# Start-up rework: conditioning vector, early adaLN shift and scale, x loading, and reordering of the first FFN1 iteration

A Trainium2 kernel in raw Bass, reviewed for correctness before it was run.

## The reference

~~~python
import jax, jax.numpy as jnp
from jax import lax
import numpy as np
D_MODEL = 1024
BATCH = 1
SEQ = 1024
DEPTH = 1
HEAD_DIM = 64
N_Q_HEADS = 8
N_KV_HEADS = 2
Q_PER_KV = N_Q_HEADS // N_KV_HEADS
ATTN_WIDTH = N_Q_HEADS * HEAD_DIM
KV_WIDTH = N_KV_HEADS * HEAD_DIM
WINDOW = 128
BLOCK = 128
ROPE_THETA = 500000.0
ROT_DIM = HEAD_DIM // 4
POOL_WINDOWS = (2, 4, 8, 16)
N_POOL_GROUPS = len(POOL_WINDOWS)
POOL_WIDTH = D_MODEL - ATTN_WIDTH
POOL_GROUP_WIDTH = POOL_WIDTH // N_POOL_GROUPS
MIX_WIDTH = ATTN_WIDTH + POOL_WIDTH
IN_PROJ_WIDTH = ATTN_WIDTH + 2 * KV_WIDTH + POOL_WIDTH
D_FF = 2816
FFN_RESIDUAL_WEIGHT = 0.5
LN_EPS = 1e-5
DEEPNORM_ALPHA = (2.0 * DEPTH) ** 0.25
DEEPNORM_BETA = (8.0 * DEPTH) ** -0.25
N_SUBLAYERS = 3
ADA_WIDTH = 3 * N_SUBLAYERS * D_MODEL
NEG_INF = -1e30
kernel_name = "hymba_swa_sink_multiscale_pool_macaron_deepnorm_adaln"
def layer_norm(x, g, b):
    xf = x.astype(jnp.float32)
    mu = jnp.mean(xf, axis=-1, keepdims=True)
    var = jnp.mean(jnp.square(xf - mu), axis=-1, keepdims=True)
    y = (xf - mu) * lax.rsqrt(var + LN_EPS)
    return (y * g.astype(jnp.float32) + b.astype(jnp.float32)).astype(x.dtype)
def modulate(h, shift, scale):
    return h * (1.0 + scale[:, None, :]) + shift[:, None, :]
def swiglu(u, w1, w3, w2):
    return (jax.nn.silu(u @ w1) * (u @ w3)) @ w2
def partial_rope(t):
    s = t.shape[1]
    inv_freq = ROPE_THETA ** (-jnp.arange(0, ROT_DIM, 2, dtype=jnp.float32) / ROT_DIM)
    ang = jnp.arange(s, dtype=jnp.float32)[:, None] * inv_freq[None, :]
    cos = jnp.cos(ang)[None, :, None, :]
    sin = jnp.sin(ang)[None, :, None, :]
    tr = t[..., :ROT_DIM].astype(jnp.float32)
    t1, t2 = tr[..., :ROT_DIM // 2], tr[..., ROT_DIM // 2:]
    rot = jnp.concatenate([t1 * cos - t2 * sin, t2 * cos + t1 * sin], axis=-1).astype(t.dtype)
    return jnp.concatenate([rot, t[..., ROT_DIM:]], axis=-1)
def sliding_window_attention(q, k, v, sinks):
    b, s = q.shape[0], q.shape[1]
    nb = s // BLOCK
    qb = q.reshape(b, nb, BLOCK, N_KV_HEADS, Q_PER_KV, HEAD_DIM)
    def band(t):
        tb = t.reshape(b, nb, BLOCK, N_KV_HEADS, HEAD_DIM)
        prev = jnp.pad(tb, ((0, 0), (1, 0), (0, 0), (0, 0), (0, 0)))[:, :-1]
        return jnp.concatenate([prev, tb], axis=2)
    kb, vb = band(k), band(v)
    scores = jnp.einsum('bnqhgd,bnkhd->bnhgqk', qb, kb).astype(jnp.float32) * (HEAD_DIM ** -0.5)
    blk = jnp.arange(nb)[:, None, None]
    qpos = blk * BLOCK + jnp.arange(BLOCK)[None, :, None]
    kpos = (blk - 1) * BLOCK + jnp.arange(2 * BLOCK)[None, None, :]
    rel = qpos - kpos
    valid = (rel >= 0) & (rel < WINDOW) & (kpos >= 0)
    scores = jnp.where(valid[None, :, None, None], scores, NEG_INF)
    sink = sinks.astype(jnp.float32).reshape(N_KV_HEADS, Q_PER_KV)[None, None, :, :, None, None]
    sink = jnp.broadcast_to(sink, scores.shape[:-1] + (1,))
    probs = jax.nn.softmax(jnp.concatenate([scores, sink], axis=-1), axis=-1)[..., :-1]
    out = jnp.einsum('bnhgqk,bnkhd->bnqhgd', probs.astype(v.dtype), vb)
    return out.reshape(b, s, N_Q_HEADS * HEAD_DIM)
def multiscale_pool(p, w_pool, pool_scale):
    b, s, _ = p.shape
    pf = p.astype(jnp.float32)
    cs = jnp.pad(jnp.cumsum(pf, axis=1), ((0, 0), (1, 0), (0, 0)))
    t = jnp.arange(s)
    means = []
    for g, w in enumerate(POOL_WINDOWS):
        sl = slice(g * POOL_GROUP_WIDTH, (g + 1) * POOL_GROUP_WIDTH)
        start = jnp.maximum(t + 1 - w, 0)
        window_sum = cs[:, t + 1, sl] - cs[:, start, sl]
        count = (t + 1 - start).astype(jnp.float32)
        means.append(window_sum / count[None, :, None])
    pooled = jnp.stack(means, axis=2)
    diff = (pooled - pf.reshape(b, s, N_POOL_GROUPS, POOL_GROUP_WIDTH)).astype(p.dtype)
    mixed = jnp.einsum('bsgc,gcd->bsgd', diff, w_pool).reshape(b, s, POOL_WIDTH)
    return mixed * pool_scale
def setup_inputs(seed: int = 0) -> dict:
    key = jax.random.key(seed)
    ks = jax.random.split(key, 24)
    L, D = DEPTH, D_MODEL
    def nrm(k, shape, scale):
        return jax.random.normal(k, shape, jnp.float32) * scale
    v_cols = jnp.ones((IN_PROJ_WIDTH,), jnp.float32).at[
        ATTN_WIDTH + KV_WIDTH:ATTN_WIDTH + 2 * KV_WIDTH].set(DEEPNORM_BETA)
    return {
        "x": nrm(ks[0], (BATCH, SEQ, D), 1.0),
        "c": nrm(ks[1], (BATCH, D), 1.0),
        "w_ada": nrm(ks[2], (L, D, ADA_WIDTH), 0.1 * D ** -0.5),
        "b_ada": nrm(ks[3], (L, ADA_WIDTH), 0.01),
        "ffn1_w1": nrm(ks[4], (L, D, D_FF), D ** -0.5),
        "ffn1_w3": nrm(ks[5], (L, D, D_FF), D ** -0.5),
        "ffn1_w2": nrm(ks[6], (L, D_FF, D), DEEPNORM_BETA * D_FF ** -0.5),
        "ln1_g": 1.0 + nrm(ks[7], (L, D), 0.05),
        "ln1_b": nrm(ks[8], (L, D), 0.05),
        "w_in": nrm(ks[9], (L, D, IN_PROJ_WIDTH), D ** -0.5) * v_cols,
        "b_in": nrm(ks[10], (L, IN_PROJ_WIDTH), 0.01),
        "attn_sinks": nrm(ks[11], (L, N_Q_HEADS), 0.5),
        "w_pool": nrm(ks[12], (L, N_POOL_GROUPS, POOL_GROUP_WIDTH, POOL_GROUP_WIDTH), POOL_GROUP_WIDTH ** -0.5),
        "pool_scale": 1.0 + nrm(ks[13], (L, POOL_WIDTH), 0.1),
        "w_out": nrm(ks[14], (L, MIX_WIDTH, D), DEEPNORM_BETA * MIX_WIDTH ** -0.5),
        "b_out": nrm(ks[15], (L, D), 0.01),
        "ln2_g": 1.0 + nrm(ks[16], (L, D), 0.05),
        "ln2_b": nrm(ks[17], (L, D), 0.05),
        "ffn2_w1": nrm(ks[18], (L, D, D_FF), D ** -0.5),
        "ffn2_w3": nrm(ks[19], (L, D, D_FF), D ** -0.5),
        "ffn2_w2": nrm(ks[20], (L, D_FF, D), DEEPNORM_BETA * D_FF ** -0.5),
        "ln3_g": 1.0 + nrm(ks[21], (L, D), 0.05),
        "ln3_b": nrm(ks[22], (L, D), 0.05),
    }
def reference(x, c, w_ada, b_ada, ffn1_w1, ffn1_w3, ffn1_w2, ln1_g, ln1_b,
              w_in, b_in, attn_sinks, w_pool, pool_scale, w_out, b_out, ln2_g, ln2_b,
              ffn2_w1, ffn2_w3, ffn2_w2, ln3_g, ln3_b):
    b, s, _ = x.shape
    h = x
    c_act = jax.nn.silu(c)
    for l in range(DEPTH):
        mods = (c_act @ w_ada[l] + b_ada[l]).astype(h.dtype)
        (sh1, sc1, gt1, sh2, sc2, gt2, sh3, sc3, gt3) = jnp.split(mods, 3 * N_SUBLAYERS, axis=-1)
        u = modulate(h, sh1, sc1)
        f = swiglu(u, ffn1_w1[l], ffn1_w3[l], ffn1_w2[l])
        h = layer_norm(DEEPNORM_ALPHA * h + FFN_RESIDUAL_WEIGHT * (1.0 + gt1[:, None, :]) * f,
                       ln1_g[l], ln1_b[l])
        u = modulate(h, sh2, sc2)
        z = u @ w_in[l] + b_in[l]
        q = z[..., :ATTN_WIDTH].reshape(b, s, N_Q_HEADS, HEAD_DIM)
        k = z[..., ATTN_WIDTH:ATTN_WIDTH + KV_WIDTH].reshape(b, s, N_KV_HEADS, HEAD_DIM)
        v = z[..., ATTN_WIDTH + KV_WIDTH:ATTN_WIDTH + 2 * KV_WIDTH].reshape(b, s, N_KV_HEADS, HEAD_DIM)
        p = z[..., ATTN_WIDTH + 2 * KV_WIDTH:]
        a = sliding_window_attention(partial_rope(q), partial_rope(k), v, attn_sinks[l])
        m = multiscale_pool(p, w_pool[l], pool_scale[l])
        y = jnp.concatenate([a, m], axis=-1) @ w_out[l] + b_out[l]
        h = layer_norm(DEEPNORM_ALPHA * h + (1.0 + gt2[:, None, :]) * y, ln2_g[l], ln2_b[l])
        u = modulate(h, sh3, sc3)
        f = swiglu(u, ffn2_w1[l], ffn2_w3[l], ffn2_w2[l])
        h = layer_norm(DEEPNORM_ALPHA * h + FFN_RESIDUAL_WEIGHT * (1.0 + gt3[:, None, :]) * f,
                       ln3_g[l], ln3_b[l])
    return h
_drawn_inputs = setup_inputs
def setup_inputs(seed=0):
    import zlib
    import numpy as np
    out = dict(_drawn_inputs(seed))
    spreads = {}
    factors = {'b_ada': 8.0, 'b_in': 21.408, 'attn_sinks': 30.059, 'b_out': 7.036}
    for name, (base, spread) in spreads.items():
        noise = np.random.default_rng([zlib.crc32(name.encode()), seed]).standard_normal(out[name].shape)
        drawn = base * np.exp(spread * noise) if base else spread * noise
        out[name] = __import__('jax').numpy.asarray(drawn.astype(out[name].dtype))
    for name, factor in factors.items():
        out[name] = (out[name] * factor).astype(out[name].dtype)
    return out
~~~

## The kernel before

This version passed the check below.

Parts that the change does not touch are left out, as marked.

~~~python
import concourse.bass as bass
from concourse import mybir
from contextlib import ExitStack
P = 128
D = 1024
S = 1024
H = 512
KC = D // P
FF = 2816
ITER = FF // (2 * P)
HEAD = 64
NH = 8
WIN = (2, 4, 8, 16)
PAD = 16
ALPHA = 2.0 ** 0.25
EPS = 1e-5
NVEC = 9
IN_W = 1280
IN_PAIRS = 5
OUT_PAIRS = 4
PAIR0 = (0, 2 * ITER + 2 * IN_PAIRS + 2 * OUT_PAIRS)
MIX0 = 2 * ITER
ADA_EARLY = 2
ADA_UNITS = NVEC - ADA_EARLY
V_BADA, V_LN, V_BOUT, V_BIN, V_PS, V_C = 0, 72, 120, 128, 138, 142
NV = 150
C_A, C_B, C_AG, C_AB, C_GATE, C_N = 0, 8, 16, 24, 32, 40
Q, K, V, PL = "q", "k", "v", "p"
Z_ORDER = ([(K, 0), (V, 0), (Q, 0), (Q, 1), (Q, 2), (Q, 3), (PL, 0), (PL, 1), (PL, 2), (PL, 3)],
           [(K, 0), (V, 0), (PL, 0), (PL, 1), (PL, 2), (PL, 3), (Q, 0), (Q, 1), (Q, 2), (Q, 3)])
Z_COL = {Q: 0, K: 4, V: 5, PL: 6}
Z_DMAS = {Q: 2, K: 1, V: 1, PL: 1}
NZ = 10
OUT0 = 2 * NZ
OUT_DMAS = 3
def pair_dmas(n):
    if n < MIX0 or n >= PAIR0[1]:
        return 2
    m = 2 * (n - MIX0)
    if m < OUT0:
        return sum(Z_DMAS[Z_ORDER[m // NZ][m % NZ + j][0]] for j in range(2))
    return 2 * OUT_DMAS
def raw_count(n):
    return 16 * sum(pair_dmas(x) for x in range(n % 2, n + 1, 2))
def above(eng, sem, n):
    if not isinstance(n, int) or n > 0:
        eng.wait_ge(sem, n)
def layer(nc, t, o_out):
    f32, f32r, u32 = mybir.dt.float32, mybir.dt.float32r, mybir.dt.uint32
    ALU, ACT, AX = mybir.AluOpType, mybir.ActivationFunctionType, mybir.AxisListType
    cur = [(nc.sbuf_base + 31) // 32 * 32]
    def at(name, shape, dtype, offset=None):
        size = 4
        for x in shape[1:]:
# ... lines 55 to 78 left out
    rstd = small[:, 8:12]
    row_max, neg_max, sink_sh, sink_exp = (small[:, 12 + 4 * i:16 + 4 * i] for i in range(4))
    row_sum, denom, recip = (small[:, 28 + 4 * i:32 + 4 * i] for i in range(3))
    sinks, neg_sinks = small[:, 40:48], small[:, 48:56]
    over = cur[0]
    g_hi = at("g_hi", [P, 2, 2, H], f32r)
    g_lo = at("g_lo", [P, 2, 2, H], f32r)
    w2_hi = at("w2_hi", [P, 2, D], f32r)
    w2_lo = at("w2_lo", [P, 2, D], f32r)
    w2_raw = at("w2_raw", [P, 2, D], f32)
    assert cur[0] <= nc.sbuf_usable_end, (cur[0], nc.sbuf_usable_end)
    x_nat = at("x_nat", [P, S // P, D], f32, over)
    ada_sb = [at(f"ada{v}", [P, KC, D], f32, u_at + v * KC * S * 4) for v in range(ADA_EARLY)]
    x_u32 = at("x_u32", [P, 2, H], f32, over + 4096)
    vec_rows = [at(f"vec_rows{r}", [P, P], f32, cur[0] - 8192 + 512 * r) for r in range(2)]
    ffn_end = cur[0]
    cur[0] = over
    q_sb = at("q_sb", [P, 4, H], f32)
    k_sb = at("k_sb", [P, S], f32)
    v_sb = at("v_sb", [P, S // P, P], f32)
    v_tr = at("v_tr", [P, H], f32)
    rope = at("rope", [P, 2, H], f32)
    probs = at("probs", [P, 4, P], f32)
    pt = at("pt", [P, 2, 4, P], f32)
    pool_in = at("pool_in", [P, 4, PAD + H], f32)
    w_pool = at("w_pool", [P, 4, P], f32)
    own_mask = at("own_mask", [P, P], f32)
    own_t = at("own_t", [P, 2, P], f32)
    inv_cnt = at("inv_cnt", [P, 4, PAD], f32)
    assert cur[0] <= nc.sbuf_usable_end, (cur[0], nc.sbuf_usable_end)
    ctx = ExitStack()
    with ctx:
        ps = ctx.enter_context(nc.psum_tensor("ps", [P, 8, H], f32))
        def sem(name):
            return ctx.enter_context(nc.semaphore(name))
        vec_in, x_in0, x_in1 = sem("vec_in"), sem("x_in0"), sem("x_in1")
        ada_in = [sem(f"ada_in{i}") for i in range(8)]
        const_ok, small_ok = sem("const_ok"), sem("small_ok")
        vec_t, vec_ok, cact_ok = sem("vec_t"), sem("vec_ok"), sem("cact_ok")
        mod0_ps, mod_ok, coef_ok = sem("mod0_ps"), sem("mod_ok"), sem("coef_ok")
        x_tr = sem("x_tr")
        raw_in = [sem("raw_in0"), sem("raw_in1")]
        wh_ok, wl_ok = sem("wh_ok"), sem("wl_ok")
        w2_in, w2h_ok, w2l_ok = sem("w2_in"), sem("w2h_ok"), sem("w2l_ok")
        ab_done, silu_ok, g_ok, gh_ok, gl_ok = (sem(n) for n in ("ab_done", "silu_ok", "g_ok", "gh_ok", "gl_ok"))
        f_done, f_used = sem("f_done"), sem("f_used")
        ada_tile = [sem("ada_tile0"), sem("ada_tile1")]
        ada_acc, ada_red = sem("ada_acc"), sem("ada_red")
        ln_sum, ln_mean, ln_cent, ln_sq, sq_used = (sem(n) for n in ("ln_sum", "ln_mean", "ln_cent", "ln_sq", "sq_used"))
        ln_var, ln_veps, ln_rstd, ln_diag, ln_bc, ln_t = (sem(n) for n in ("ln_var", "ln_veps", "ln_rstd", "ln_diag", "ln_bc", "ln_t"))
        u32_ok, uh_ok, ul_ok, acc_ok = (sem(n) for n in ("u32_ok", "uh_ok", "ul_ok", "acc_ok"))
        z_done, z_used, o_used = sem("z_done"), sem("z_used"), sem("o_used")
# ... lines 131 to 149 left out
        def load_ffn_pair(sp, f, i, j):
            for a, w in enumerate((w1[f], w3[f])):
                src = w.rearrange("(k p) n -> p k n", p=P)[:, :, bass.ds(i * (2 * P) + j * P, P)]
                sp.dma_start(w_raw[j][:, a], src).then_inc(raw_in[j], 16)
        def load_w2(sp, f, i):
            src = w2[f].rearrange("(m j p) n -> m p j n", p=P, j=2)[bass.ds(i, 1)]
            sp.dma_start(w2_raw[:, :, :], src.rearrange("m p j n -> (m p) j n")).then_inc(w2_in, 16)
        def load_mix_pair(sp, n):
            for j in range(2):
                m = 2 * (n - MIX0) + j
                dst = w_raw[n % 2][:, j]
                if m < OUT0:
                    kind, c = Z_ORDER[m // NZ][m % NZ]
                    src = t["w_in"].rearrange("(k p) n -> p k n", p=P)
                    if kind == Q:
                        for a in range(2):
                            col = (4 * a + c) * HEAD
                            sp.dma_start(dst[:, :, a * HEAD:(a + 1) * HEAD], src[:, :, col:col + HEAD]).then_inc(raw_in[n % 2], 16)
                    else:
                        col = (Z_COL[kind] + c) * P
                        sp.dma_start(dst, src[:, :, col:col + P]).then_inc(raw_in[n % 2], 16)
                else:
                    col = (m - OUT0) % KC * P
                    wo = t["w_out"][:, col:col + P]
                    for a in range(2):
                        src = wo[a * 4 * HEAD:(a + 1) * 4 * HEAD].rearrange("(c d) n -> d c n", d=HEAD)
                        sp.dma_start(dst[a * HEAD:(a + 1) * HEAD, 0:4], src).then_inc(raw_in[n % 2], 16)
                    src = wo[NH * HEAD:].rearrange("(k p) n -> p k n", p=P)
                    sp.dma_start(dst[:, 4:8], src).then_inc(raw_in[n % 2], 16)
        block = ctx.enter_context(nc.Block())
        @block.sync
        def _(sp):
            rows = [(0, 0, t["b_ada"], 72), (0, 72, t["ln1_g"], 8), (0, 80, t["ln1_b"], 8), (0, 88, t["ln2_g"], 8),
                    (0, 96, t["ln2_b"], 8), (0, 104, t["ln3_g"], 8), (0, 112, t["ln3_b"], 8), (0, 120, t["b_out"], 8),
                    (1, 4, t["b_in"][:, 512:IN_W], 6), (1, 10, t["pool_scale"], 4), (1, 14, t["c"], 8)]
            for r, row, src, n in rows:
                sp.dma_start(vec_rows[r][row:row + n, :], src.rearrange("a (n p) -> (a n) p", p=P)).then_inc(vec_in, 16)
            for a in range(2):
                src = t["b_in"][:, a * 256:(a + 1) * 256].rearrange("a (c d) -> (a c) d", d=HEAD)
                sp.dma_start(vec_rows[1][0:4, a * HEAD:(a + 1) * HEAD], src).then_inc(vec_in, 16)
            sp.dma_start(sinks, t["attn_sinks"].broadcast_to([P, NH])).then_inc(sink_in, 16)
            wa = t["w_ada"].rearrange("(k p) n -> p k n", p=P)
            for v in (1, 0):
                for c in range(4):
                    sp.dma_start(ada_sb[v][:, :, c * 256:(c + 1) * 256], wa[:, :, v * D + c * 256:v * D + (c + 1) * 256]) \
                      .then_inc(ada_in[4 * v + c], 16)
            x_rows = t["x"].rearrange("(b p) n -> p b n", p=P)
            load_ffn_pair(sp, 0, 0, 0)
            sp.dma_start(x_nat[:, 0:4], x_rows[:, 0:4]).then_inc(x_in0, 16)
            sp.dma_start(x_nat[:, 4:8], x_rows[:, 4:8]).then_inc(x_in1, 16)
            load_ffn_pair(sp, 0, 0, 1)
            sp.wait_ge(vec_ok, 1)
            load_w2(sp, 0, 0)
            def prefetch(f, i, last=False):
                n = PAIR0[f] + 2 * i
                for j in range(2):
                    sp.wait_ge(wl_ok, n + 1 + j)
                    if not last:
                        load_ffn_pair(sp, f, i + 1, j)
                    elif f == 0:
                        load_mix_pair(sp, MIX0 + j)
                if not last:
                    sp.wait_ge(w2l_ok, (ITER * f + i + 1) * 2)
                    load_w2(sp, f, i + 1)
# ... lines 214 to 219 left out
            for j in range(2):
                sp.wait_ge(wl_ok, PAIR0[1] + j - 1)
                load_ffn_pair(sp, 1, 0, j)
            sp.wait_ge(yl_ok, 16)
# ... lines 224 to 233 left out
                sp.wait_ge(stored[s], 16 * (2 * KC // 4))
        @block.gpsimd
        def _(pool):
            pool.memset(ident[:, :], 0.0).then_inc(small_ok, 1)
            pool.memset(ones[:, :], 1.0).then_inc(small_ok, 1)
            pool.memset(mean_w[:, :], 1.0 / D).then_inc(small_ok, 1)
            pool.memset(half_pow, -0.5).then_inc(small_ok, 1)
            pool.wait_ge(small_ok, 4)
            pool.affine_select(out=ident[:, :], in_=ident[:, :], compare_op=ALU.not_equal, fill=1.0,
                               base=0, pattern=[[-1, P]], channel_multiplier=1).then_inc(const_ok, 1)
            wa = t["w_ada"].rearrange("(k p) n -> p k n", p=P)
            def ada_tiles(i):
                for k in range(KC):
                    above(pool, ada_acc, i * KC + k - 1)
                    pool.dma_start(scratch[:, k % 2, :], wa[:, k, bass.ds(i * D + ADA_EARLY * D, D)]).then_inc(ada_tile[k % 2], 16)
            ada_tiles(0)
            with pool.Fori(1, ADA_UNITS) as i:
                ada_tiles(i)
            def power(s):
                pool.wait_ge(ln_veps, s + 1)
                pool.tensor_tensor(rstd, var_eps, half_pow, ALU.pow).then_inc(ln_rstd, 1)
            def rope_tables(h):
                pool.dma_start(rope[:, 0], t["rope_cos"][:, tok(h)]).then_inc(rope_in, 16)
                pool.dma_start(rope[:, 1], t["rope_sin"][:, tok(h)]).then_inc(rope_in, 16)
            power(0)
            pool.wait_ge(f_done, ITER * 2 * KC)
            rope_tables(0)
            pool.dma_start(w_pool[:, :, :], t["w_pool"].rearrange("g c d -> c g d")).then_inc(tab_in, 16)
            pool.dma_start(inv_cnt[:, :, :], t["inv_count"]).then_inc(tab_in, 16)
            pool.memset(own_mask[:, :], 1.0).then_inc(mask_ok, 1)
            pool.memset(own_t[:, :, :], 1.0).then_inc(mask_ok, 1)
            pool.wait_ge(mask_ok, 2)
            pool.affine_select(out=own_mask[:, :], in_=own_mask[:, :], compare_op=ALU.is_ge, fill=0.0,
                               base=0, pattern=[[-1, P]], channel_multiplier=1).then_inc(mask_ok, 1)
# ... lines 268 to 271 left out
            power(1)
            pool.wait_ge(rope_ok, 5)
            rope_tables(1)
            for s in range(2, 6):
# ... lines 276 to 281 left out
        def _(pe):
            def chunk_product(out, slot, a, h, stage=None):
                for k in range(KC):
                    if stage is not None:
                        pe.wait_ge(ul_ok, KC * stage + k + 1)
                    mm = split_product(pe, out, w_hi[slot][:, a, k], w_lo[slot][:, a, k],
                                       u_hi[:, k, tok(h)], u_lo[:, k, tok(h)], k == 0, k == KC - 1)
                return mm
            def up(f, i, j, h, stage=None, between=None):
                e = 4 * (ITER * f + i) + 2 * h + j
                pe.wait_ge(wl_ok, PAIR0[f] + 2 * i + j + 1)
                above(pe, g_ok, e - 1)
                chunk_product(ps[:, 2 * j], j, 0, h, stage).then_inc(ab_done, 1)
                if between:
                    between()
                chunk_product(ps[:, 2 * j + 1], j, 1, h).then_inc(ab_done, 1)
            def down(f, i, h, d0=0, d1=KC):
# ... lines 299 to 301 left out
                for d in range(d0, d1):
                    above(pe, f_used, 2 * KC * (ITER * f + i) + KC * h + d - 1)
                    out = ps[:, 4 + d % 2]
                    for j in range(2):
                        mm = split_product(pe, out, w2_hi[:, j, d * P:(d + 1) * P], w2_lo[:, j, d * P:(d + 1) * P],
                                           g_hi[:, h, j], g_lo[:, h, j], j == 0, j == 1)
                    mm.then_inc(f_done, 1)
            def ada_reduce(i):
                pe.wait_ge(ada_acc, KC * i + KC)
                for c in range(KC):
                    mm = pe.matmul(ps[:, 6, c:c + 1], scratch[:, 2, c * P:(c + 1) * P], ones[:, 0:1], start=True, stop=True)
                mm.then_inc(ada_red, 1)
            def mean(s):
                pe.wait_ge(ln_sum, s + 1)
                pe.matmul(ps[:, 6], mean_w[:, :], scratch[:, 0, 0:H], start=True, stop=True).then_inc(ln_mean, 1)
            def variance(s):
                pe.wait_ge(sq_used, KC * (s + 1))
                for b in range(4):
                    mm = pe.matmul(ps[:, 7, b:b + 1], scratch[:, 0, H + b * P:H + (b + 1) * P], mean_w[:, 0:1], start=True, stop=True)
                mm.then_inc(ln_var, 1)
            def spread(s):
                pe.wait_ge(ln_diag, s + 1)
                pe.matmul(ps[:, 7], ones[:, :], scratch[:, 1, 0:H], start=True, stop=True).then_inc(ln_bc, 1)
            pe.wait_ge(const_ok, 1)
            pe.wait_ge(vec_in, 16 * 13)
            pe.transpose(ps[:, 2, 0:P], vec_rows[0][:, :], ident[:, :]).then_inc(vec_t, 1)
            pe.transpose(ps[:, 2, P:NV], vec_rows[1][0:NV - P, :], ident[0:NV - P, 0:NV - P]).then_inc(vec_t, 1)
            def x_transpose(r):
                h, c = r // KC, r % KC
                above(pe, ul_ok, r - 3)
                for b in range(4):
                    mm = pe.transpose(ps[:, 4 + r % 4, b * P:(b + 1) * P], x_nat[:, 4 * h + b, c * P:(c + 1) * P], ident[:, :])
                mm.then_inc(x_tr, 1)
            pe.wait_ge(cact_ok, 1)
            for v in (1, 0):
                for c in range(KC):
                    if c % 2 == 0:
                        pe.wait_ge(ada_in[4 * v + c // 2], 16)
                    for k in range(KC):
                        mm = pe.matmul(ps[:, 3, v * KC + c:v * KC + c + 1], ada_sb[v][:, k, c * P:(c + 1) * P],
                                       c_act[:, k:k + 1], start=(k == 0), stop=(k == KC - 1))
            mm.then_inc(mod0_ps, 1)
            pe.wait_ge(x_in0, 16)
            for r in range(KC):
                x_transpose(r)
            def ffn(f):
                if f == 0:
                    def more_x():
                        pe.wait_ge(x_in1, 16)
                        for r in range(KC, KC + 4):
                            x_transpose(r)
                    up(0, 0, 0, 0, stage=0, between=more_x)
                    for r in range(KC + 4, 2 * KC):
                        x_transpose(r)
                    up(0, 0, 1, 0)
                    ada_reduce(0)
                    down(0, 0, 0)
                    up(0, 0, 0, 1, stage=1)
                else:
                    pe.wait_ge(o_used, 2 * KC)
                    up(1, 0, 0, 0, stage=4)
                    mean(3)
                    up(1, 0, 1, 0, between=lambda: variance(3))
                    spread(3)
                    down(1, 0, 0)
                    up(1, 0, 0, 1, stage=5)
                up(f, 0, 1, 1)
                def steady(i, ada):
                    up(f, i, 0, 0)
                    up(f, i, 1, 0)
                    down(f, i - 1, 1)
                    up(f, i, 0, 1)
                    up(f, i, 1, 1)
                    down(f, i, 0)
                    if ada:
                        ada_reduce(i)
                if f == 0:
                    with pe.Fori(1, ADA_UNITS) as i:
                        steady(i, True)
                with pe.Fori(ADA_UNITS if f == 0 else 1, ITER - 1) as i:
                    steady(i, False)
                i, s = ITER - 1, 4 * f
# ... lines 384 to 394 left out
            ffn(0)
            def project(m, stage=None):
                if m < 2:
                    pe.wait_ge(g_ok, 4 * ITER)
# ... lines 399 to 404 left out
                h = m // NZ if m < OUT0 else (m - OUT0) // KC
                chunk_product(ps[:, m % 2], m // 2 % 2, m % 2, h, stage).then_inc(z_done, 1)
            def v_transposes(h):
                pe.wait_ge(z_used, NZ * h + 2)
                for b in range(4):
                    mm = pe.transpose(ps[:, 4 + 2 * h, b * P:(b + 1) * P], v_tr[:, b * P:(b + 1) * P], ident[:, :])
                mm.then_inc(v_t, 1)
            def scores(n):
                b, kv = n // 2, n % 2
                pe.wait_ge(rope_ok, 5 if n < 8 else 10)
                above(pe, sel_ok, n)
                rows = slice(kv * HEAD, (kv + 1) * HEAD)
                q0 = b % 4 * P
                for c in range(4):
                    out = ps[:, 2 + c // 2, c % 2 * 2 * P:(c % 2 + 1) * 2 * P]
                    k0, out = (0, out[:, P:]) if b == 0 else ((b - 1) * P, out)
                    mm = pe.matmul(out, q_sb[rows, c, q0:q0 + P], k_sb[rows, k0:(b + 1) * P], start=True, stop=True)
                mm.then_inc(sc_done, 1)
            def transposes(n):
                pe.wait_ge(prob_ok, n + 1)
                for c in range(4):
                    mm = pe.transpose(ps[:, 4, c * P:(c + 1) * P], probs[:, c], ident[:, :])
                mm.then_inc(t_done, 1)
            def values(n):
                b = n // 2
# ... lines 430 to 433 left out
                if b > 0:
                    mm = pe.matmul(ps[:, 5], v_sb[:, b - 1], pt[:, 1], start=False, stop=True)
                mm.then_inc(pv_done, 1)
            def pool_mix(r):
                pe.wait_ge(diff_ok, r + 1)
                pe.wait_ge(tab_in, 32)
                above(pe, pl_ok, r)
                pe.matmul(ps[:, 7], w_pool[:, r % 4], hid[:, 2 + r % 2, PAD:], start=True, stop=True).then_inc(pool_done, 1)
            project(0, stage=2)
            project(1)
# ... lines 444 to 490 left out
            def finish(r):
# ... lines 492 to 494 left out
                for b in range(4):
                    mm = pe.transpose(ps[:, r % 2, b * P:(b + 1) * P], acc[:, c, h * H + b * P:h * H + (b + 1) * P], ident[:, :])
                mm.then_inc(fin_t, 1)
            for r in range(KC):
                finish(r)
# ... lines 500 to 505 left out
        def _(act):
# ... lines 507 to 516 left out
            def silu(f, i, j, h):
                e = 4 * (ITER * f + i) + 2 * h + j
                act.wait_ge(ab_done, 2 * e + 1)
                act.activation(hid[:, j, 0:H], ps[:, 2 * j], ACT.Silu).then_inc(silu_ok, 1)
            def gate_hi(f, i, j, h):
                e = 4 * (ITER * f + i) + 2 * h + j
# ... lines 523 to 525 left out
            def squares(s):
                h = s % 2
                for c in range(KC):
                    act.wait_ge(ln_cent, KC * s + c + 1)
                    if c >= 2:
                        act.wait_ge(sq_used, KC * s + c - 1)
                    act.activation(scratch[:, 1 + c % 2, H:], acc[:, c, tok(h)], ACT.Square).then_inc(ln_sq, 1)
            def input_hi(st, c):
                h, n, cf = st % 2, KC * st + c, C_N * (st // 2)
                act.wait_ge(u32_ok, n + 1)
                if st < 2:
                    act.activation(acc[:, c, tok(h)], ps[:, 4 + (KC * h + c) % 4], ACT.Copy, scale=ALPHA).then_inc(acc_ok, 1)
                else:
                    act.activation(acc[:, c, tok(h)], acc[:, c, tok(h)], ACT.Identity, bias=coef[:, cf + C_AB + c:cf + C_AB + c + 1],
                                   scale=coef[:, cf + C_AG + c:cf + C_AG + c + 1]).then_inc(acc_ok, 1)
                act.activation(u_hi[:, c, tok(h)], new_input(st, c), ACT.Copy).then_inc(uh_ok, 1)
            def finish(r):
                act.wait_ge(fin_t, r + 1)
                above(act, stored[r % 4], 16 * (r // 4))
                act.activation(w_raw[0][:, r % 4 // 2, 4 * (r % 2):4 * (r % 2) + 4], ps[:, r % 2].rearrange("p (b n) -> p b n", b=4),
                               ACT.Copy).then_inc(fin_sb, 1)
            act.wait_ge(vec_ok, 1)
            act.activation(c_act[:, :], vec[:, V_C:V_C + KC], ACT.Silu).then_inc(cact_ok, 1)
            w_split(0, 0, raw_count(0), None)
            def ffn(f):
                st, s = 4 * f, 4 * f - 1
                last = ITER - 1
                if f == 0:
                    for c in range(KC):
                        input_hi(0, c)
                    w_split(1, 1, raw_count(1), None)
                    for c in range(KC):
                        input_hi(1, c)
                        if c == 3:
                            silu(0, 0, 0, 0)
                            gate_hi(0, 0, 0, 0)
                    w2_split(0, 0)
                else:
# ... lines 564 to 569 left out
                if f == 1:
                    for c in range(KC):
                        input_hi(5, c)
                def half1(i):
                    for j in range(2):
                        silu(f, i, j, 1)
# ... lines 576 to 604 left out
            def drain(m):
# ... lines 606 to 621 left out
                col = V_BIN + Z_COL[kind] + c
                act.activation(dst, ps[:, m % 2], ACT.Identity, bias=vec[:, col:col + 1]).then_inc(z_used, 1)
            def v_store(h):
                act.wait_ge(v_t, h + 1)
# ... lines 626 to 640 left out
            def attn_hi(n):
                b, rows = n // 2, slice(n % 2 * HEAD, (n % 2 + 1) * HEAD)
                act.wait_ge(pv_done, n + 1)
                act.activation(u_hi[rows, 0:4, b * P:(b + 1) * P], ps[rows, 5].rearrange("p (c q) -> p c q", c=4), ACT.Copy).then_inc(yh_ok, 1)
            def pool_hi(r):
                h, g = r // 4, r % 4
                act.wait_ge(pool_done, r + 1)
                act.activation(u_hi[:, 4 + g, tok(h)], ps[:, 7], ACT.Copy, scale=vec[:, V_PS + g:V_PS + g + 1]).then_inc(ph_ok, 1)
            for c in range(KC):
                input_hi(2, c)
# ... lines 651 to 708 left out
        def _(dve):
# ... lines 710 to 718 left out
            def gated(f_, i, j, h):
# ... lines 720 to 722 left out
                above(dve, gl_ok, e - 1)
                dve.tensor_tensor(hid[:, 2 + j, 0:H], hid[:, j, 0:H], ps[:, 2 * j + 1], ALU.mult).then_inc(g_ok, 1)
                dve.wait_ge(gh_ok, e + 1)
                dve.tensor_tensor(g_lo[:, h, j], hid[:, 2 + j, 0:H], g_hi[:, h, j].bitcast(f), ALU.subtract).then_inc(gl_ok, 1)
            def residual(f_, i, h, d0=0, d1=KC):
                cf = C_N * (0 if f_ == 0 else 2) + C_GATE
                for d in range(d0, d1):
# ... lines 730 to 732 left out
                    dve.scalar_tensor_tensor(acc[:, d, tok(h)], ps[:, 4 + d % 2], coef[:, cf + d:cf + d + 1], acc[:, d, tok(h)],
                                             ALU.mult, ALU.add).then_inc(f_used, 1)
            def ada_step(i, k):
                dve.wait_ge(ada_tile[k % 2], 16 * (4 * i + k // 2 + 1))
                if k == 0:
                    above(dve, ada_red, i)
                    dve.tensor_scalar(scratch[:, 2], scratch[:, k % 2], c_act[:, k:k + 1], None, ALU.mult).then_inc(ada_acc, 1)
                else:
                    dve.wait_ge(ada_acc, KC * i + k)
                    dve.scalar_tensor_tensor(scratch[:, 2], scratch[:, k % 2], c_act[:, k:k + 1], scratch[:, 2],
                                             ALU.mult, ALU.add).then_inc(ada_acc, 1)
            def ada_store(i):
                dve.wait_ge(ada_red, i + 1)
                cols = bass.ds(i * KC + ADA_EARLY * KC, KC)
                dve.tensor_tensor(mods[:, cols], ps[:, 6, 0:KC], vec[:, cols], ALU.add).then_inc(mod_ok, 1)
            chain = [0]
            def coef_op(what, *args):
# ... lines 750 to 770 left out
            def total(s):
                h = s % 2
                dve.tensor_reduce(scratch[:, 0, 0:H], acc[:, :, tok(h)].rearrange("p c n -> p n c"), AX.X, ALU.add).then_inc(ln_sum, 1)
            def centre(s):
                h = s % 2
                dve.wait_ge(ln_mean, s + 1)
                sq_sum = scratch[:, 0, H:]
                def add_square(c):
# ... lines 779 to 782 left out
                    else:
                        dve.wait_ge(sq_used, KC * s + c)
                        dve.tensor_tensor(sq_sum, sq_sum, sq, ALU.add).then_inc(sq_used, 1)
                for c in range(KC):
                    dve.tensor_tensor(acc[:, c, tok(h)], acc[:, c, tok(h)], ps[:, 6], ALU.subtract).then_inc(ln_cent, 1)
                    if c >= 2:
                        add_square(c - 2)
                add_square(KC - 2)
                add_square(KC - 1)
            def deviation(s):
                dve.wait_ge(ln_var, s + 1)
                dve.tensor_scalar(var_eps, ps[:, 7, 0:4], EPS, None, ALU.add).then_inc(ln_veps, 1)
            def diagonal(s):
                dve.wait_ge(ln_rstd, s + 1)
                dve.tensor_tensor(scratch[:, 1, 0:H].rearrange("p (b n) -> p b n", b=4),
                                  ident[:, :].unsqueeze(1).broadcast_to([P, 4, P]),
                                  rstd.unsqueeze(2).broadcast_to([P, 4, P]), ALU.mult).then_inc(ln_diag, 1)
            def input_chunks(st, c0=0, c1=KC, tail=True):
                h, cf = st % 2, C_N * (st // 2)
                def low(c):
# ... lines 803 to 805 left out
                for c in range(c0, c1):
                    a, b = (coef[:, cf + x + c:cf + x + c + 1] for x in (C_A, C_B))
                    if st < 2:
                        dve.wait_ge(x_tr, KC * st + c + 1)
                        src = ps[:, 4 + (KC * h + c) % 4]
                    else:
                        s = st - 2
                        if c == 0:
                            dve.wait_ge(ln_bc, s + 1)
                        src = acc[:, c, tok(h)]
                        dve.tensor_tensor(src, src, ps[:, 7], ALU.mult).then_inc(ln_t, 1)
                        dve.wait_ge(ln_t, KC * s + c + 1)
                    above(dve, ul_ok, KC * st + c - 1)
                    dve.tensor_scalar(new_input(st, c), src, a, b, ALU.mult, ALU.add).then_inc(u32_ok, 1)
                    if c >= 1:
                        low(c - 1)
                if c1 == KC:
                    low(KC - 1)
            dve.wait_ge(vec_t, 2)
            dve.tensor_copy(vec[:, :], ps[:, 2, 0:NV]).then_inc(vec_ok, 1)
            w_low(0, 0)
            dve.wait_ge(sink_in, 16)
            dve.tensor_scalar(neg_sinks, sinks, -1.0, None, ALU.mult).then_inc(sink_ok, 1)
            dve.wait_ge(mod0_ps, 1)
            dve.tensor_tensor(mods[:, 0:2 * KC], ps[:, 3, 0:2 * KC], vec[:, 0:2 * KC], ALU.add).then_inc(mod_ok, 1)
            dve.wait_ge(mod_ok, 1)
            coef_op(dve.tensor_scalar, coef[:, C_A:C_A + KC], mods[:, KC:2 * KC], 1.0, None, ALU.add)
            coef_op(dve.tensor_copy, coef[:, C_B:C_B + KC], mods[:, 0:KC])
            def ffn(f_):
                last = ITER - 1
                if f_ == 0:
                    input_chunks(0)
                    w_low(1, 1)
                    input_chunks(1, 0, 4)
                    gated(0, 0, 0, 0)
                    input_chunks(1, 4, KC)
                    w2_low(0, 0)
                    for k in range(KC):
                        ada_step(0, k)
                    gated(0, 0, 1, 0)
                    ada_store(0)
                    dve.wait_ge(mod_ok, 2)
                    coef_op(dve.tensor_scalar, coef[:, C_GATE:C_GATE + KC], mods[:, 2 * KC:3 * KC], 1.0, None, ALU.add)
                    coef_op(dve.tensor_scalar, coef[:, C_GATE:C_GATE + KC], coef[:, C_GATE:C_GATE + KC], 0.5, None, ALU.mult)
                else:
                    total(3)
                    gated(1, 0, 0, 0)
                    w2_low(1, 0)
                    centre(3)
                    deviation(3)
                    diagonal(3)
                    gated(1, 0, 1, 0)
                    input_chunks(5)
                residual(f_, 0, 0)
                def half1(i):
                    for j in range(2):
                        gated(f_, i, j, 1)
                        w_low(j, PAIR0[f_] + 2 * i + 2 + j)
                half1(0)
                def steady(i, ada):
                    gated(f_, i, 0, 0)
                    if ada:
                        for k in range(0, 3):
                            ada_step(i, k)
                    gated(f_, i, 1, 0)
                    residual(f_, i - 1, 1)
                    w2_low(f_, i)
                    if ada:
                        for k in range(3, KC):
                            ada_step(i, k)
                    half1(i)
                    residual(f_, i, 0)
                    if ada:
                        ada_store(i)
                if f_ == 0:
                    with dve.Fori(1, ADA_UNITS) as i:
                        steady(i, True)
                    dve.wait_ge(mod_ok, 1 + ADA_UNITS)
                    coefs(1)
                    coefs(2)
                with dve.Fori(ADA_UNITS if f_ == 0 else 1, last) as i:
                    steady(i, False)
                s = 4 * f_
                gated(f_, last, 0, 0)
                gated(f_, last, 1, 0)
                residual(f_, last - 1, 1)
                w2_low(f_, last)
# ... lines 893 to 913 left out
            def last_chunks(h, c0, c1):
                s = 4 + h
                for c in range(c0, c1):
# ... lines 917 to 919 left out
                    src = acc[:, c, tok(h)]
                    dve.tensor_tensor(src, src, ps[:, 7], ALU.mult).then_inc(ln_t, 1)
                    dve.wait_ge(ln_t, KC * s + c + 1)
                    dve.tensor_scalar(src, src, g, b, ALU.mult, ALU.add).then_inc(fin_ok, 1)
            ffn(0)
            def rotate(r, x):
# ... lines 926 to 932 left out
                dve.wait_ge(shuf_ok, r + 1)
                dve.tensor_tensor(tmp, tmp, rope[:, 1], ALU.mult).then_inc(rope_s, 1)
                dve.tensor_tensor(x, x, rope[:, 0], ALU.mult).then_inc(rope_c, 1)
                dve.wait_ge(rope_s, r + 1)
                dve.wait_ge(rope_c, r + 1)
                dve.tensor_tensor(x, x, tmp, ALU.add).then_inc(rope_ok, 1)
            def rotate_unit(m):
                h = m // NZ
# ... lines 941 to 944 left out
            def windows(r):
# ... lines 946 to 953 left out
                for q in range(steps):
                    dst = hid[:, order[q]]
                    lo = 2 * n - 1
                    dve.tensor_tensor(dst[:, lo:], src[:, lo:], src[:, lo - n:PAD + H - n], ALU.add).then_inc(win_ok, 1)
                    wins[0] += 1
                    dve.wait_ge(win_ok, wins[0])
# ... lines 960 to 962 left out
                if h == 0:
                    dve.wait_ge(tab_in, 32)
                    dve.tensor_tensor(out[:, PAD:2 * PAD], src[:, PAD:2 * PAD], inv_cnt[:, g], ALU.mult).then_inc(win_ok, 1)
                    wins[0] += 1
                    dve.wait_ge(win_ok, wins[0])
                    dve.tensor_tensor(out[:, PAD:2 * PAD], out[:, PAD:2 * PAD], x[:, PAD:2 * PAD], ALU.subtract).then_inc(win_ok, 1)
                    wins[0] += 1
                dve.scalar_tensor_tensor(out[:, PAD + first:], src[:, PAD + first:], 1.0 / WIN[g], x[:, PAD + first:],
                                         ALU.mult, ALU.subtract).then_inc(diff_ok, 1)
                if h == 0:
                    dve.wait_ge(diff_ok, r + 1)
# ... lines 974 to 1109 left out
_PARAMS = ["w_ada", "b_ada", "ffn1_w1", "ffn1_w3", "ffn1_w2", "ln1_g", "ln1_b", "w_in", "b_in", "attn_sinks", "w_pool",
# ... lines 1111 to 1124 left out
def kernel(**inputs):
# ... lines 1126 to 1134 left out
    t = {name: nc.dram_tensor(name, a.shape, mybir.dt.from_np(a.dtype), kind="ExternalInput").ap() for name, a in arrays.items()}
    out = nc.dram_tensor("out", (S, D), mybir.dt.float32, kind="ExternalOutput").ap()
# ... lines 1137 to 1140 left out
~~~

## The change

The change shortens the time before the first FFN matmul. `c` gets its own small load on the scalar queue, is transposed into PSUM and goes straight through Silu. VectorE then accumulates the first two adaLN columns row chunk by row chunk as `w_ada` arrives, and ones-column matmuls finish the sums. The x load is split by columns, and the first FFN1 iteration is reordered so that TensorE runs all four `up` products before the first `down`, with VectorE work rearranged to match.

~~~diff
--- before.py
+++ after.py
@@ -21,10 +21,10 @@
 PAIR0 = (0, 2 * ITER + 2 * IN_PAIRS + 2 * OUT_PAIRS)
 MIX0 = 2 * ITER
 ADA_EARLY = 2
 ADA_UNITS = NVEC - ADA_EARLY
-V_BADA, V_LN, V_BOUT, V_BIN, V_PS, V_C = 0, 72, 120, 128, 138, 142
-NV = 150
+V_BADA, V_LN, V_BOUT, V_BIN, V_PS = 0, 72, 120, 128, 138
+NV = 142
 C_A, C_B, C_AG, C_AB, C_GATE, C_N = 0, 8, 16, 24, 32, 40
 Q, K, V, PL = "q", "k", "v", "p"
 Z_ORDER = ([(K, 0), (V, 0), (Q, 0), (Q, 1), (Q, 2), (Q, 3), (PL, 0), (PL, 1), (PL, 2), (PL, 3)],
            [(K, 0), (V, 0), (PL, 0), (PL, 1), (PL, 2), (PL, 3), (Q, 0), (Q, 1), (Q, 2), (Q, 3)])
@@ -90,8 +90,9 @@
     x_nat = at("x_nat", [P, S // P, D], f32, over)
     ada_sb = [at(f"ada{v}", [P, KC, D], f32, u_at + v * KC * S * 4) for v in range(ADA_EARLY)]
     x_u32 = at("x_u32", [P, 2, H], f32, over + 4096)
     vec_rows = [at(f"vec_rows{r}", [P, P], f32, cur[0] - 8192 + 512 * r) for r in range(2)]
+    c_rows = at("c_rows", [KC, P], f32, cur[0] - 8192 + 1024)
     ffn_end = cur[0]
     cur[0] = over
     q_sb = at("q_sb", [P, 4, H], f32)
     k_sb = at("k_sb", [P, S], f32)
@@ -110,10 +111,12 @@
     with ctx:
         ps = ctx.enter_context(nc.psum_tensor("ps", [P, 8, H], f32))
         def sem(name):
             return ctx.enter_context(nc.semaphore(name))
-        vec_in, x_in0, x_in1 = sem("vec_in"), sem("x_in0"), sem("x_in1")
-        ada_in = [sem(f"ada_in{i}") for i in range(8)]
+        c_in, c_tr, vec_in, x_in1 = sem("c_in"), sem("c_tr"), sem("vec_in"), sem("x_in1")
+        x_in0 = [sem("x_in00"), sem("x_in01")]
+        ada_in = [sem(f"ada_in{i}") for i in range(ADA_EARLY * KC)]
+        early_acc = [sem(f"early_acc{v}") for v in range(ADA_EARLY)]
         const_ok, small_ok = sem("const_ok"), sem("small_ok")
         vec_t, vec_ok, cact_ok = sem("vec_t"), sem("vec_ok"), sem("cact_ok")
         mod0_ps, mod_ok, coef_ok = sem("mod0_ps"), sem("mod_ok"), sem("coef_ok")
         x_tr = sem("x_tr")
@@ -178,25 +181,16 @@
                     sp.dma_start(dst[:, 4:8], src).then_inc(raw_in[n % 2], 16)
         block = ctx.enter_context(nc.Block())
         @block.sync
         def _(sp):
-            rows = [(0, 0, t["b_ada"], 72), (0, 72, t["ln1_g"], 8), (0, 80, t["ln1_b"], 8), (0, 88, t["ln2_g"], 8),
-                    (0, 96, t["ln2_b"], 8), (0, 104, t["ln3_g"], 8), (0, 112, t["ln3_b"], 8), (0, 120, t["b_out"], 8),
-                    (1, 4, t["b_in"][:, 512:IN_W], 6), (1, 10, t["pool_scale"], 4), (1, 14, t["c"], 8)]
-            for r, row, src, n in rows:
-                sp.dma_start(vec_rows[r][row:row + n, :], src.rearrange("a (n p) -> (a n) p", p=P)).then_inc(vec_in, 16)
-            for a in range(2):
-                src = t["b_in"][:, a * 256:(a + 1) * 256].rearrange("a (c d) -> (a c) d", d=HEAD)
-                sp.dma_start(vec_rows[1][0:4, a * HEAD:(a + 1) * HEAD], src).then_inc(vec_in, 16)
-            sp.dma_start(sinks, t["attn_sinks"].broadcast_to([P, NH])).then_inc(sink_in, 16)
-            wa = t["w_ada"].rearrange("(k p) n -> p k n", p=P)
             for v in (1, 0):
-                for c in range(4):
-                    sp.dma_start(ada_sb[v][:, :, c * 256:(c + 1) * 256], wa[:, :, v * D + c * 256:v * D + (c + 1) * 256]) \
-                      .then_inc(ada_in[4 * v + c], 16)
+                for k in range(KC):
+                    sp.dma_start(ada_sb[v][:, k], t["w_ada"][k * P:(k + 1) * P, v * D:(v + 1) * D]).then_inc(ada_in[v * KC + k], 16)
             x_rows = t["x"].rearrange("(b p) n -> p b n", p=P)
+            for half in range(2):
+                cols = slice(half * H, (half + 1) * H)
+                sp.dma_start(x_nat[:, 0:4, cols], x_rows[:, 0:4, cols]).then_inc(x_in0[half], 16)
             load_ffn_pair(sp, 0, 0, 0)
-            sp.dma_start(x_nat[:, 0:4], x_rows[:, 0:4]).then_inc(x_in0, 16)
             sp.dma_start(x_nat[:, 4:8], x_rows[:, 4:8]).then_inc(x_in1, 16)
             load_ffn_pair(sp, 0, 0, 1)
             sp.wait_ge(vec_ok, 1)
             load_w2(sp, 0, 0)
@@ -245,8 +239,9 @@
             def ada_tiles(i):
                 for k in range(KC):
                     above(pool, ada_acc, i * KC + k - 1)
                     pool.dma_start(scratch[:, k % 2, :], wa[:, k, bass.ds(i * D + ADA_EARLY * D, D)]).then_inc(ada_tile[k % 2], 16)
+            pool.wait_ge(x_in0[1], 16)
             ada_tiles(0)
             with pool.Fori(1, ADA_UNITS) as i:
                 ada_tiles(i)
             def power(s):
@@ -322,51 +317,50 @@
             def spread(s):
                 pe.wait_ge(ln_diag, s + 1)
                 pe.matmul(ps[:, 7], ones[:, :], scratch[:, 1, 0:H], start=True, stop=True).then_inc(ln_bc, 1)
             pe.wait_ge(const_ok, 1)
-            pe.wait_ge(vec_in, 16 * 13)
+            pe.wait_ge(c_in, 16)
+            pe.transpose(ps[:, 3, 0:KC], c_rows[:, :], ident[0:KC, 0:KC]).then_inc(c_tr, 1)
+            pe.wait_ge(vec_in, 16 * 12)
             pe.transpose(ps[:, 2, 0:P], vec_rows[0][:, :], ident[:, :]).then_inc(vec_t, 1)
             pe.transpose(ps[:, 2, P:NV], vec_rows[1][0:NV - P, :], ident[0:NV - P, 0:NV - P]).then_inc(vec_t, 1)
             def x_transpose(r):
                 h, c = r // KC, r % KC
                 above(pe, ul_ok, r - 3)
                 for b in range(4):
                     mm = pe.transpose(ps[:, 4 + r % 4, b * P:(b + 1) * P], x_nat[:, 4 * h + b, c * P:(c + 1) * P], ident[:, :])
                 mm.then_inc(x_tr, 1)
-            pe.wait_ge(cact_ok, 1)
             for v in (1, 0):
+                pe.wait_ge(early_acc[v], KC)
                 for c in range(KC):
-                    if c % 2 == 0:
-                        pe.wait_ge(ada_in[4 * v + c // 2], 16)
-                    for k in range(KC):
-                        mm = pe.matmul(ps[:, 3, v * KC + c:v * KC + c + 1], ada_sb[v][:, k, c * P:(c + 1) * P],
-                                       c_act[:, k:k + 1], start=(k == 0), stop=(k == KC - 1))
+                    mm = pe.matmul(ps[:, 3, v * KC + c:v * KC + c + 1], acc[:, v, c * P:(c + 1) * P], ones[:, 0:1], start=True, stop=True)
             mm.then_inc(mod0_ps, 1)
-            pe.wait_ge(x_in0, 16)
             for r in range(KC):
+                if r % 4 == 0:
+                    pe.wait_ge(x_in0[r // 4], 16)
                 x_transpose(r)
             def ffn(f):
                 if f == 0:
-                    def more_x():
+                    def more_x(r0, r1):
                         pe.wait_ge(x_in1, 16)
-                        for r in range(KC, KC + 4):
+                        for r in range(r0, r1):
                             x_transpose(r)
-                    up(0, 0, 0, 0, stage=0, between=more_x)
-                    for r in range(KC + 4, 2 * KC):
-                        x_transpose(r)
-                    up(0, 0, 1, 0)
+                    up(0, 0, 0, 0, stage=0, between=lambda: more_x(KC, KC + 4))
+                    up(0, 0, 1, 0, between=lambda: more_x(KC + 4, KC + 6))
+                    more_x(KC + 6, 2 * KC)
+                    up(0, 0, 0, 1, stage=1)
+                    up(0, 0, 1, 1)
                     ada_reduce(0)
                     down(0, 0, 0)
-                    up(0, 0, 0, 1, stage=1)
                 else:
                     pe.wait_ge(o_used, 2 * KC)
                     up(1, 0, 0, 0, stage=4)
                     mean(3)
                     up(1, 0, 1, 0, between=lambda: variance(3))
                     spread(3)
                     down(1, 0, 0)
                     up(1, 0, 0, 1, stage=5)
-                up(f, 0, 1, 1)
+                    up(1, 0, 1, 1)
                 def steady(i, ada):
                     up(f, i, 0, 0)
                     up(f, i, 1, 0)
                     down(f, i - 1, 1)
@@ -543,10 +537,20 @@
                 act.wait_ge(fin_t, r + 1)
                 above(act, stored[r % 4], 16 * (r // 4))
                 act.activation(w_raw[0][:, r % 4 // 2, 4 * (r % 2):4 * (r % 2) + 4], ps[:, r % 2].rearrange("p (b n) -> p b n", b=4),
                                ACT.Copy).then_inc(fin_sb, 1)
-            act.wait_ge(vec_ok, 1)
-            act.activation(c_act[:, :], vec[:, V_C:V_C + KC], ACT.Silu).then_inc(cact_ok, 1)
+            act.dma_start(c_rows[:, :], t["c"].rearrange("a (n p) -> (a n) p", p=P)).then_inc(c_in, 16)
+            rows = [(0, 0, t["b_ada"], 72), (0, 72, t["ln1_g"], 8), (0, 80, t["ln1_b"], 8), (0, 88, t["ln2_g"], 8),
+                    (0, 96, t["ln2_b"], 8), (0, 104, t["ln3_g"], 8), (0, 112, t["ln3_b"], 8), (0, 120, t["b_out"], 8),
+                    (1, 4, t["b_in"][:, 512:IN_W], 6), (1, 10, t["pool_scale"], 4)]
+            for r, row, src, n in rows:
+                act.dma_start(vec_rows[r][row:row + n, :], src.rearrange("a (n p) -> (a n) p", p=P)).then_inc(vec_in, 16)
+            for a in range(2):
+                src = t["b_in"][:, a * 256:(a + 1) * 256].rearrange("a (c d) -> (a c) d", d=HEAD)
+                act.dma_start(vec_rows[1][0:4, a * HEAD:(a + 1) * HEAD], src).then_inc(vec_in, 16)
+            act.dma_start(sinks, t["attn_sinks"].broadcast_to([P, NH])).then_inc(sink_in, 16)
+            act.wait_ge(c_tr, 1)
+            act.activation(c_act[:, :], ps[:, 3, 0:KC], ACT.Silu).then_inc(cact_ok, 1)
             w_split(0, 0, raw_count(0), None)
             def ffn(f):
                 st, s = 4 * f, 4 * f - 1
                 last = ITER - 1
@@ -820,11 +824,20 @@
                     if c >= 1:
                         low(c - 1)
                 if c1 == KC:
                     low(KC - 1)
+            dve.wait_ge(cact_ok, 1)
+            for v in (1, 0):
+                for k in range(KC):
+                    dve.wait_ge(ada_in[v * KC + k], 16)
+                    if k == 0:
+                        dve.tensor_scalar(acc[:, v], ada_sb[v][:, k], c_act[:, k:k + 1], None, ALU.mult).then_inc(early_acc[v], 1)
+                    else:
+                        dve.wait_ge(early_acc[v], k)
+                        dve.scalar_tensor_tensor(acc[:, v], ada_sb[v][:, k], c_act[:, k:k + 1], acc[:, v],
+                                                 ALU.mult, ALU.add).then_inc(early_acc[v], 1)
             dve.wait_ge(vec_t, 2)
             dve.tensor_copy(vec[:, :], ps[:, 2, 0:NV]).then_inc(vec_ok, 1)
-            w_low(0, 0)
             dve.wait_ge(sink_in, 16)
             dve.tensor_scalar(neg_sinks, sinks, -1.0, None, ALU.mult).then_inc(sink_ok, 1)
             dve.wait_ge(mod0_ps, 1)
             dve.tensor_tensor(mods[:, 0:2 * KC], ps[:, 3, 0:2 * KC], vec[:, 0:2 * KC], ALU.add).then_inc(mod_ok, 1)
@@ -833,17 +846,26 @@
             coef_op(dve.tensor_copy, coef[:, C_B:C_B + KC], mods[:, 0:KC])
             def ffn(f_):
                 last = ITER - 1
                 if f_ == 0:
-                    input_chunks(0)
+                    input_chunks(0, 0, 1)
+                    w_low(0, 0)
+                    input_chunks(0, 1, KC)
                     w_low(1, 1)
                     input_chunks(1, 0, 4)
                     gated(0, 0, 0, 0)
                     input_chunks(1, 4, KC)
+                    gated(0, 0, 1, 0)
+                    for k in range(4):
+                        ada_step(0, k)
                     w2_low(0, 0)
-                    for k in range(KC):
+                    gated(0, 0, 0, 1)
+                    for k in range(4, 6):
                         ada_step(0, k)
-                    gated(0, 0, 1, 0)
+                    w_low(0, 2)
+                    for k in range(6, KC):
+                        ada_step(0, k)
+                    gated(0, 0, 1, 1)
                     ada_store(0)
                     dve.wait_ge(mod_ok, 2)
                     coef_op(dve.tensor_scalar, coef[:, C_GATE:C_GATE + KC], mods[:, 2 * KC:3 * KC], 1.0, None, ALU.add)
                     coef_op(dve.tensor_scalar, coef[:, C_GATE:C_GATE + KC], coef[:, C_GATE:C_GATE + KC], 0.5, None, ALU.mult)
@@ -855,14 +877,24 @@
                     deviation(3)
                     diagonal(3)
                     gated(1, 0, 1, 0)
                     input_chunks(5)
-                residual(f_, 0, 0)
-                def half1(i):
-                    for j in range(2):
-                        gated(f_, i, j, 1)
-                        w_low(j, PAIR0[f_] + 2 * i + 2 + j)
-                half1(0)
+                    residual(1, 0, 0)
+                def half1(i, ada=False):
+                    gated(f_, i, 0, 1)
+                    w_low(0, PAIR0[f_] + 2 * i + 2)
+                    if ada:
+                        for k in range(6, KC):
+                            ada_step(i, k)
+                    gated(f_, i, 1, 1)
+                    if f_ == 0 or not isinstance(i, int):
+                        residual(f_, i, 0)
+                    w_low(1, PAIR0[f_] + 2 * i + 3)
+                if f_ == 0:
+                    residual(0, 0, 0)
+                    w_low(1, 3)
+                else:
+                    half1(0)
                 def steady(i, ada):
                     gated(f_, i, 0, 0)
                     if ada:
                         for k in range(0, 3):
@@ -870,12 +902,11 @@
                     gated(f_, i, 1, 0)
                     residual(f_, i - 1, 1)
                     w2_low(f_, i)
                     if ada:
-                        for k in range(3, KC):
+                        for k in range(3, 6):
                             ada_step(i, k)
-                    half1(i)
-                    residual(f_, i, 0)
+                    half1(i, ada)
                     if ada:
                         ada_store(i)
                 if f_ == 0:
                     with dve.Fori(1, ADA_UNITS) as i:
~~~

## The check

The check is the build for the chip, then a run in the instruction-level simulator with its race detector on. The run must end, and the outputs must be finite and agree with the reference within bounds. The ways it can end:

A. it passes
B. a data race: two accesses to the same memory (SBUF, PSUM or DRAM) that nothing orders, a PSUM bank conflict among them
C. a semaphore race: a wait that different increments can meet, or an increment or clear that is not ordered with a wait and can change what the wait sees
D. deadlock or hang: instructions wait on each other for ever, whether the build finds the cycle, the simulator stops, or the run times out
E. NaN or inf turns up in an output or on the way
F. wrong values: finite, but they differ from the reference by more than the check allows
G. a read of memory that was never written or still holds another tile's data, or an access out of bounds
H. the build refuses the kernel: no space, an operand or instruction that the hardware rules do not allow, or a check of the builder such as low-precision accumulation
I. the chip stops the program with an error

## The review, before the run

**Early adaLN sums.** The 16 `ada_in` semaphores each receive one DMA and one wait of 16. **Early adaLN sums continue:** VectorE adds eight terms into `acc[:, v]`, each after the first guarded by `dve.wait_ge(early_acc[v], k)`. TensorE waits `early_acc[v], KC`, which is 8 of 8. The ones matmul sums over partitions into column `v*KC+c`, the layout `mods` expects. ScalarE overwrites `acc` only after `u32_ok`, which follows `mod0_ps`. `ada_sb` shares bytes with `u_hi`/`u_lo`, and the same chain orders those. Safe.

**PSUM bank 3.** The transpose of `c` goes to `ps[:, 3, 0:KC]`. ScalarE reads it after `c_tr`. TensorE writes the bank again only after `early_acc`, which follows `cact_ok`. Safe.

**Vector rows.** There are now 10 + 2 = 12 DMAs on `vec_in`, and the wait is `16 * 12`. `NV - P` = 14 rows are filled: 4 + 6 + 4. `c_rows` lies at +1024 in `w2_raw`, after the two 512-byte `vec_rows`. `load_w2` still waits for `vec_ok`. Safe.

**x.** `x_in0[r // 4]` matches the column halves. The deepest new wait, `x_transpose(15)`, needs `ul_ok` of 12. `low(3)` supplies it, and that runs at c = 4 once `x_tr` reaches 13. No cycle.

**First iteration.**
- `up` for e = 2 and 3 needs `g_ok` 1 and 2. `gated(0,0,0,0)` and `gated(0,0,1,0)` come earlier on VectorE.
- `ada_reduce(0)` needs eight steps, all issued before `gated(0,0,1,1)`.
- `w_low` still raises `wl_ok` in the order 0, 1, 2, 3.
- `g_hi[:, 1]` overlaps `x_u32`, but `up(0,0,0,1)` waits for `ul_ok` up to 16 first.
- `w2_hi` overlaps the second half of `x_nat`, and ScalarE reaches it only after `u32_ok` 16.

**Steady loop.** `residual(f_, i, 0)` now precedes `w_low(1, ...)`. It needs `down(i, 0)`, which depends on nothing later on VectorE. For FFN2, `half1(0)` skips the residual because it was already done. The unseen tail could matter if it calls `half1(last)` with an integer in FFN1, because that would add a second residual. This is a small doubt.

**`vec`, the place that deserves the least trust.** VectorE writes it:

`dve.tensor_copy(vec[:, :], ps[:, 2, 0:NV]).then_inc(vec_ok, 1)`

Two operations later VectorE reads it:

`dve.tensor_tensor(mods[:, 0:2 * KC], ps[:, 3, 0:2 * KC], vec[:, 0:2 * KC], ALU.add)`

The waits between them are `sink_in` and `mod0_ps`. Before the change, `mod0_ps` carried the order: ScalarE waited `vec_ok`, made `c_act` and raised `cact_ok`. TensorE waited for that and then raised `mod0_ps`.

Now ScalarE waits `c_tr` instead. TensorE waits `early_acc`, whose 16 increments all precede the vec copy on VectorE. So `mod0_ps` can be raised without the copy having finished. `sink_in` comes from a DMA queued before `c_tr`. The only remaining waiter on `vec_ok` in this stretch is SP, for `load_w2`, and nothing returns from there before `mods`.

The write and the read are therefore on one engine with no semaphore between them. The Trainium skill (VectorE page) says that the per-op drain does not make a same-engine read after write safe. It also says one intervening op removes the staleness on the chip, and `neg_sinks` does intervene, so silicon might give the right numbers. A detector that wants an ordering edge would still object.

The rest of the kernel is written for such a detector. `dve.wait_ge(mod_ok, 1)` guards a same-engine read, `rotate` waits for both `rope_s` and `rope_c`, and `above(dve, ul_ok, ...)` guards even same-engine buffer reuse. Later readers of `vec` are covered by `vec_ok` → SP → `w2_in` → ScalarE → `w2h_ok`. Only the early `mods` read is bare. A `dve.wait_ge(vec_ok, 1)` before it would close it.

**Numerics and build.** The adaLN sum keeps the fp32 form already used for the later units. Roughly a dozen more semaphores remain below the 256 on the core, of which some are reserved. The APs match shapes already in use.

A 0.19, B 0.70, C 0.01, D 0.03, E 0.01, F 0.03, G 0.01, H 0.02, I 0.00

Forecast: B

## The result

The version failed with a data race.

~~~text
RaceCondition: Single-core race (core 0)
READ(vec_63) without proper synchronization with prior op WRITE(vec_63) which is DVE instruction #17, but this READ is only synchronized with DVE instructions through #16.
Prior Instruction I-5401 : DVE TensorCopy wait:S[vec_t]>=2 out=[dt.float32@vec_63_set:[[142, 128], [1, 142]]] in=[dt.float32@ps_set+1024:[[4096, 128], [1, 142]]]  update:S[vec_ok]++1
Current Instruction I-5405 : DVE TensorTensor wait:S[mod0_ps]>=1 out=[dt.float32@mods_64_set:[[72, 128], [1, 16]]] in=[dt.float32@ps_set+1536:[[4096, 128], [1, 16]], dt.float32@vec_63_set:[[142, 128], [1, 16]]] op=AluOpType.add  update:S[mod_ok]++1
~~~

## The repair

A later version passed the same check. Against the failing version:

~~~diff
--- before.py
+++ after.py
@@ -833,18 +833,19 @@
                         dve.tensor_scalar(acc[:, v], ada_sb[v][:, k], c_act[:, k:k + 1], None, ALU.mult).then_inc(early_acc[v], 1)
                     else:
                         dve.wait_ge(early_acc[v], k)
                         dve.scalar_tensor_tensor(acc[:, v], ada_sb[v][:, k], c_act[:, k:k + 1], acc[:, v],
                                                  ALU.mult, ALU.add).then_inc(early_acc[v], 1)
             dve.wait_ge(vec_t, 2)
             dve.tensor_copy(vec[:, :], ps[:, 2, 0:NV]).then_inc(vec_ok, 1)
             dve.wait_ge(sink_in, 16)
             dve.tensor_scalar(neg_sinks, sinks, -1.0, None, ALU.mult).then_inc(sink_ok, 1)
+            dve.wait_ge(vec_ok, 1)
             dve.wait_ge(mod0_ps, 1)
             dve.tensor_tensor(mods[:, 0:2 * KC], ps[:, 3, 0:2 * KC], vec[:, 0:2 * KC], ALU.add).then_inc(mod_ok, 1)
             dve.wait_ge(mod_ok, 1)
             coef_op(dve.tensor_scalar, coef[:, C_A:C_A + KC], mods[:, KC:2 * KC], 1.0, None, ALU.add)
             coef_op(dve.tensor_copy, coef[:, C_B:C_B + KC], mods[:, 0:KC])
             def ffn(f_):
                 last = ITER - 1
                 if f_ == 0:
                     input_chunks(0, 0, 1)
~~~

## Why

The fault is an ordering edge that the change removed without replacing. VectorE writes `vec` and reads it back a little later:

`dve.tensor_copy(vec[:, :], ps[:, 2, 0:NV]).then_inc(vec_ok, 1)`

`dve.tensor_tensor(mods[:, 0:2 * KC], ps[:, 3, 0:2 * KC], vec[:, 0:2 * KC], ALU.add).then_inc(mod_ok, 1)`

Before the change, the wait on `mod0_ps` ordered the two, by way of two other engines. The copy raised `vec_ok`. ScalarE ran `act.wait_ge(vec_ok, 1)`, computed `c_act` from `vec` and raised `cact_ok`. TensorE ran `pe.wait_ge(cact_ok, 1)`, did the matmuls and raised `mod0_ps`. When VectorE passed `mod0_ps`, the copy had to be complete.

The change takes `c` out of `vec`. ScalarE now waits `c_tr` and reads `ps[:, 3, 0:KC]`, so `cact_ok` no longer depends on the copy. TensorE's wait on `cact_ok` is replaced by `pe.wait_ge(early_acc[v], KC)`.

The numbers in the message follow. In the code shown, VectorE first does eight accumulation steps for each of two values of `v`, which are instructions #1 to #16. The copy is #17. TensorE's two waits for 8 cover exactly those 16 increments, so passing `mod0_ps` proves VectorE's work "through #16" and nothing about #17. The tool says just that: the read in I-5405 waits `S[mod0_ps]>=1`, and the write is I-5401, "DVE instruction #17". The printed shapes agree: 142 columns written, 16 read.

The intervening `dve.wait_ge(sink_in, 16)` does not help. That semaphore is raised by a DMA which ScalarE issues before `act.wait_ge(c_tr, 1)`, and the DMA does not depend on the copy. `neg_sinks` raises `sink_ok`, which VectorE does not wait on here.

The repair adds one line before the read: `dve.wait_ge(vec_ok, 1)`. The copy is the only shown producer of `vec_ok`, and it increments once on completion, so the wait passes only when the copy has finished. This is a real cure: it restores the missing dependency instead of hiding the access from the check. It adds no cycle: the copy comes before the new wait on VectorE, the copy's own wait is on `vec_t`, and TensorE raises `vec_t` before its `early_acc` waits. The repair changes nothing else, and the repaired version passed. The x split, the reordered first FFN iteration, the new `half1` and the PSUM bank 3 reuse therefore did not need to change.

The report names one race; later VectorE reads of `vec` in the failing version were ordered by `dve.wait_ge(mod_ok, 1)`, which comes right after the `mods` read. The added wait covers later VectorE reads as well, and ScalarE work that waits on VectorE results issued after it. It stays open whether the values would have been right with the race detector off (not run).

## On a chip

The Trainium skill's VectorE page says that the drain after each operation does not make a same-engine read after write safe, and reports stale reads when no semaphore stands between two consecutive operations. It also reports that one intervening VectorE operation removed the staleness in the measured cases, and the `neg_sinks` operation sits between these two, so the chip may well have read correct values. That rests on the page and on code order; this pair was not run on a chip.

## The review in hindsight

The review was right, and named the write, the read and the missing wait that the repair adds. The deciding step was to ask what `mod0_ps` used to prove and what it proves now: "TensorE waits `early_acc`, whose 16 increments all precede the vec copy on VectorE." That is the tool's "through #16" against "#17". It also checked the other wait in the gap, `sink_in`, and did not let engine order or the intervening `neg_sinks` stand in for a semaphore.

One statement went further than its evidence. "Only the early `mods` read is bare" rests on a path through `w2_in` and `w2h_ok`, whose ScalarE and VectorE parts are in lines left out. The passing repair does not test it, because the new wait orders the later VectorE reads too.

## What to carry to other kernels

When a change removes a wait or gives a semaphore a different producer chain, list what the old chain ordered by transitivity, including writes and reads on a single engine, and find a surviving edge for each. Here a wait whose chain ran through two other engines had ordered a VectorE write before a later VectorE read. Count the producer's instructions against what the remaining wait proves: a wait that covers 16 instructions says nothing about the 17th. Program order on VectorE is not a substitute for a semaphore, for the race detector or by the skill's VectorE page.
